# A change to a kernel

A Trainium2 kernel in Tile for eight cores. Each change is traced through the code before it is run; then its result is given, and at the end why.

## The inputs

From the reference program:

~~~python
D_MODEL = 2048
BATCH = 1
SEQ = 256
DEPTH = 1
CHUNK = 64
D_MIX = D_MODEL
D_ATTN = D_MIX // 2
D_POOL = D_MIX - D_ATTN
HEAD_DIM = 128
N_HEADS = D_ATTN // HEAD_DIM
POOL_WINDOWS = (2, 4, 8, 16)
N_POOL_GROUPS = len(POOL_WINDOWS)
POOL_GROUP_DIM = D_POOL // N_POOL_GROUPS
D_FF = ((8 * D_MODEL // 3 + 127) // 128) * 128
Q_BLOCK = 128
N_MOD = 9
D_IN_PROJ = 3 * D_ATTN + N_HEADS + D_POOL
EPS = 1e-6
kernel_name = "hybrid_fox_pool_macaron_block"
_drawn_inputs = setup_float32
def setup_float32(seed: int = 0) -> dict:
    key = jax.random.key(0)
    ks = jax.random.split(key, 20)
    L = DEPTH
    return {
        "x": _nrm(ks[0], (BATCH, SEQ, D_MODEL), 1.0),
        "c": _nrm(ks[1], (BATCH, D_MODEL), 1.0),
        "w_ada": _nrm(ks[2], (L, D_MODEL, N_MOD * D_MODEL), 0.5 * D_MODEL ** -0.5),
        "b_ada": _nrm(ks[3], (L, N_MOD * D_MODEL), 0.02),
        "ffn1_norm_g": 1.0 + _nrm(ks[4], (L, D_MODEL), 0.05),
        "ffn1_w_in": _nrm(ks[5], (L, D_MODEL, 2 * D_FF), D_MODEL ** -0.5),
        "ffn1_w_out": _nrm(ks[6], (L, D_FF, D_MODEL), D_FF ** -0.5),
        "mix_norm_g": 1.0 + _nrm(ks[7], (L, D_MODEL), 0.05),
        "w_in": _nrm(ks[8], (L, D_MODEL, D_IN_PROJ), D_MODEL ** -0.5),
        "b_forget": jax.random.uniform(ks[9], (L, N_HEADS), jnp.float32, 1.0, 4.0),
        "q_norm_g": 1.0 + _nrm(ks[10], (L, HEAD_DIM), 0.05),
        "k_norm_g": 1.0 + _nrm(ks[11], (L, HEAD_DIM), 0.05),
        "pool_w": _nrm(ks[12], (L, N_POOL_GROUPS, POOL_GROUP_DIM, POOL_GROUP_DIM), POOL_GROUP_DIM ** -0.5),
        "pool_scale": 1.0 + _nrm(ks[13], (L, D_POOL), 0.1),
        "w_out": _nrm(ks[14], (L, D_MIX, D_MODEL), D_MIX ** -0.5),
        "ffn2_norm_g": 1.0 + _nrm(ks[15], (L, D_MODEL), 0.05),
        "ffn2_w_in": _nrm(ks[16], (L, D_MODEL, 2 * D_FF), D_MODEL ** -0.5),
        "ffn2_w_out": _nrm(ks[17], (L, D_FF, D_MODEL), D_FF ** -0.5),
        "final_norm_g": 1.0 + _nrm(ks[18], (D_MODEL,), 0.05),
    }
def setup_float32(seed=0):
    import zlib
    import numpy as np
    out = dict(_drawn_inputs(seed))
    spreads = {}
    factors = {'b_ada': 2.884,
     'ffn1_norm_g': 7.48,
     'mix_norm_g': 5.109,
     'q_norm_g': 8.0,
     'k_norm_g': 8.0,
     'pool_scale': 2.864,
     'ffn2_norm_g': 7.303}
    for name, (base, spread) in spreads.items():
        noise = np.random.default_rng([zlib.crc32(name.encode()), seed]).standard_normal(out[name].shape)
        drawn = base * np.exp(spread * noise) if base else spread * noise
        out[name] = __import__('jax').numpy.asarray(drawn.astype(out[name].dtype))
    for name, factor in factors.items():
        out[name] = (out[name] * factor).astype(out[name].dtype)
    return out
def setup_inputs():
    return {k: jnp.asarray(v).astype(jnp.bfloat16) for k, v in setup_float32(0).items()}
~~~

## The kernel

This version passes the check below.

~~~python
import concourse.bass as bass
from concourse import mybir
BF = mybir.dt.bfloat16
F32 = mybir.dt.float32
I32 = mybir.dt.int32
AF = mybir.ActivationFunctionType
ALU = mybir.AluOpType
AX = mybir.AxisListType
GROUPS = [list(range(8))]
FF = 688
EPS = 1e-6
NEG = -1.0e30
KT = [(0, 115), (115, 115), (230, 115), (345, 115), (460, 114), (574, 114)]
CB = [(0, 256), (256, 256), (512, 176)]
AG_GROUPS = [[0, 1], [2], [3, 4], [5], [6, 7], [8]]
def input_shard_spec():
    a = ("core_a", "core_b", "hbm")
    return {
        "c": (None, a),
        "w_ada": (None, a, None),
        "ffn1_w_out": (None, a, None),
        "ffn2_w_out": (None, a, None),
        "b_forget": (None, a),
    }
def kernel(tc, ins, outs):
    nc = tc.nc
    out = outs[0]
    V, A, T, P = nc.vector, nc.scalar, nc.tensor, nc.gpsimd
    pid = nc.sync.partition_id()
    grp = pid // 2
    vpid = nc.vector.partition_id()
    vgrp = vpid // 2
    def mm(o, l, r, start, stop):
        return T.matmul(o, l, r, start=start, stop=stop)
    with tc.sbuf_pool(name="const", bufs=1) as cp, tc.sbuf_pool(
        name="wts", bufs=1
    ) as wp, tc.sbuf_pool(name="act", bufs=1) as ap_, tc.psum_pool(
        name="ps", bufs=1
    ) as pp:
        def bank(i, shape=(128, 512), dt=F32, name="bk"):
            return pp.tile(list(shape), dt, name=f"{name}{i}", tag=f"b{i}", bufs=1)
        gall = cp.tile([36, 9, 512], BF, name="gall")
        gath = [gall[:, g[0] : g[-1] + 1, :] for g in AG_GROUPS]
        wfall = cp.tile([128, 8, 2, 8], BF, name="wfall")
        rs = [cp.tile([128, 2048], BF, name=f"rs{h}") for h in range(2)]
        hz = [cp.tile([128, 128, 16], BF, name=f"hz{h}") for h in range(2)]
        ofull = [hz[h][:].rearrange("p t k -> p (t k)").rearrange("p (r f) -> p r f", r=8) for h in range(2)]
        shared = [gall[:], wfall[:]] + [t[:] for t in rs + hz]
        coll = tc.collective(replica_groups=GROUPS, shared_outs=shared, sems=29)
        cc = coll.__enter__()
        nsem = [0]
        def send(dst, src, acquire=None, **pat):
            sem = cc.sems[nsem[0]]
            nsem[0] += 1
            inc = cc.remote_dma_broadcast_einops(dst, src, remote_sem=sem, **pat)
            cc.wait_inc(sem, inc, acquire=[acquire if acquire is not None else dst])
        man = tc.manual_schedule()
        man.__enter__()
        wdmas = []
        small = []
        def sync_after(d, inst, why):
            tc.add_manual_dep(
                d.ins,
                inst.ins.name,
                mybir.DependencyInfo(mybir.DependencyClass.Sync, mybir.DependencyReason.DATA),
                reason=why,
            )
        def wdma(o, i, rate=330.0, hold=None):
            d = nc.sync.dma_start(out=o, in_=i)
            n = 2
            for v in o.shape:
                n *= v
            ahead, j = 0.0, len(wdmas) - 1
            while j >= 0 and ahead < 2.4:
                ahead += wdmas[j][1]
                j -= 1
            if j >= 0:
                sync_after(d, wdmas[j][0], "queue depth")
            if hold is not None:
                sync_after(d, hold, "an exchange goes first")
            wdmas.append((d, n / rate / 1e3))
            if small and (len(wdmas) <= 8 or len(wdmas) > 30):
                nc.sync.dma_start(**small.pop(0))
            return d
        xin, zns = [], []
        def load_x(h):
            t = wp.tile([128, 2048], BF, name=f"x{h}", tag="wo", bufs=6)
            zns.append(wp.tile([128, 2048], BF, name=f"zn{h}", tag="wo", bufs=6))
            for q in range(1 + h):
                n = 2048 // (1 + h)
                nc.sync.dma_start(
                    out=t[:, q * n : q * n + n],
                    in_=ins["x"][0, h * 128 : h * 128 + 128, q * n : q * n + n],
                )
            xin.append(t)
        ada_src = ins["w_ada"][0].rearrange("(k p) n -> p k n", p=128)
        ada_w = {}
        def load_ada(c, hold=None):
            t = wp.tile([128, 2, 2048], BF, name="ada", bufs=3)
            for q in range(4):
                wdma(
                    t[:, :, q * 512 : q * 512 + 512],
                    ada_src[:, :, c * 2048 + q * 512 : c * 2048 + q * 512 + 512],
                    hold=None if q else hold,
                )
            ada_w[c] = t
        def load_win(name, hold=None, at=1):
            src = ins[name][0].rearrange("(k p) (two n) -> p k two n", p=128, two=2)
            ts = []
            for k in range(16):
                t = wp.tile([128, 2, FF], BF, name="win", bufs=16)
                for a in range(2):
                    wdma(t[:, a, :], src[:, k, a, bass.ds(pid * FF, FF)], hold=hold if k == at and a == 0 else None)
                ts.append(t)
            return ts
        def load_wo(name, hold=None):
            src = ins[name][0]
            ts = []
            for i, (o, n) in enumerate(KT):
                t = wp.tile([128, 2048], BF, name="wo", bufs=6)
                for q in range(2):
                    wdma(
                        t[0:n, q * 1024 : q * 1024 + 1024],
                        src[o : o + n, q * 1024 : q * 1024 + 1024],
                        hold=None if i or q else hold,
                    )
                ts.append(t)
            return ts
        cv = cp.tile([2, 128], BF, name="cv")
        A.dma_start(out=cv[:], in_=ins["c"][0, :].rearrange("(k p) -> k p", p=128))
        load_x(0)
        wf = cp.tile([128, 2, 8], BF, name="wf")
        small.append(
            dict(
                out=wf[:],
                in_=ins["w_in"][0, bass.ds(pid * 256, 256), 3072:3080].rearrange("(k p) n -> p k n", p=128),
            )
        )
        vecs = cp.tile([51, 128], BF, name="vecs")
        for i, n in enumerate(["ffn1_norm_g", "mix_norm_g", "ffn2_norm_g"]):
            small.append(dict(out=vecs[i * 16 : i * 16 + 16, :], in_=ins[n][0, :].rearrange("(k p) -> k p", p=128)))
        bsrc = ins["b_ada"][0, :].rearrange("(c a f) -> a c f", c=9, a=4)
        small.append(dict(out=gall[32:36, :, :], in_=bsrc[:, :, :]))
        small.append(dict(out=vecs[48:49, :], in_=ins["q_norm_g"][0:1, :]))
        small.append(dict(out=vecs[49:50, :], in_=ins["k_norm_g"][0:1, :]))
        small.append(dict(out=vecs[50:51, :], in_=ins["pool_scale"][0:1, bass.ds(pid * 128, 128)]))
        load_ada(0)
        load_ada(1)
        load_x(1)
        xo = ap_.tile([128, 2048], BF, name="y", bufs=2)
        small.append(
            dict(
                out=xo[0:32, :],
                in_=ins["x"][0].rearrange("(h r) d -> h r d", h=2)[:, bass.ds(pid * 16, 16), :],
            )
        )
        bfg = cp.tile([128, 1], BF, name="bfg")
        small.append(dict(out=bfg[:], in_=ins["b_forget"][0:1, 0:1].to_broadcast([128, 1])))
        gfin = cp.tile([128, 256], BF, name="gfin")
        vi = cp.tile([128, 128], F32, name="vi")
        P.iota(vi[:], [[1, 128]], base=0, channel_multiplier=-1, allow_small_or_imprecise_dtypes=True)
        ri = cp.tile([36, 1], I32, name="ri")
        P.iota(ri[:], [[0, 1]], base=0, channel_multiplier=1)
        fi = cp.tile([128, 128], F32, name="fi")
        P.iota(fi[:], [[1, 128]], base=1, channel_multiplier=0, allow_small_or_imprecise_dtypes=True)
        vm = cp.tile([128, 128], I32, name="vm")
        P.iota(vm[:], [[1, 128]], base=128, channel_multiplier=-1)
        bi = cp.tile([128, 128], F32, name="bi")
        P.iota(bi[:], [[1, 8], [0, 16]], base=0, channel_multiplier=0, allow_small_or_imprecise_dtypes=True)
        ident = cp.tile([128, 128], BF, name="ident")
        V.tensor_scalar(ident[:], vi[:], 0.0, None, op0=ALU.is_equal)
        rif = cp.tile([36, 1], F32, name="rif")
        V.tensor_scalar(ri[:], ri[:], 3, None, op0=ALU.bitwise_and)
        V.tensor_copy(rif[:], ri[:])
        sel4 = cp.tile([36, 4], BF, name="sel4")
        V.tensor_scalar(sel4[:], fi[0:36, 0:4], -1.0, rif[:, 0:1], op0=ALU.add, op1=ALU.is_equal)
        epsb = cp.tile([128, 1], F32, name="epsb")
        V.memset(epsb[:], EPS)
        mhalf = cp.tile([128, 16], F32, name="mhalf")
        V.memset(mhalf[:], -0.5)
        def rsqrt_n(dst, src, n):
            m = ap_.tile([128, 2], F32, name="msm", bufs=2)
            w = src.shape[1]
            V.tensor_scalar(m[:, 0:w], src, n * EPS, None, op0=ALU.add)
            P.tensor_tensor(dst, m[:, 0:w], mhalf[:, 0:w], op=ALU.pow)
        zT = [None, None]
        ssx = cp.tile([128, 2, 4], F32, name="ssx")
        def prep_x(h):
            ss = ssx[:, h, :]
            zn, x = zns[h], xin[h]
            if h:
                A.activation(zn[:], x[:], AF.Square, accum_out=ss[:, 2:3])
                rsqrt_n(ss[:, 3:4], ss[:, 2:3], 2048)
                return
            A.activation(zn[:, 0:1024], x[:, 0:1024], AF.Square, accum_out=ss[:, 0:1])
            V.scalar_tensor_tensor(
                zn[:, 1024:2048], x[:, 1024:2048], 1.0, x[:, 1024:2048],
                op0=ALU.mult, op1=ALU.mult, accum_out=ss[:, 1:2],
            )
            V.tensor_add(ss[:, 2:3], ss[:, 0:1], ss[:, 1:2])
            rsqrt_n(ss[:, 3:4], ss[:, 2:3], 2048)
            scale_x(0)
        def scale_x(h):
            for g in range(2):
                c = slice(g * 1024, g * 1024 + 1024)
                V.tensor_scalar(zns[h][:, c], xin[h][:, c], ssx[:, h, 3:4], 2048.0**0.5, op0=ALU.mult, op1=ALU.mult)
        wz = cp.tile([128, 512], BF, name="wz")
        V.memset(wz[:], 0.5)
        def warm(n, b):
            pw = bank(b, name="warm")
            for _ in range(n):
                mm(pw[:], ident[:], wz[:], True, True)
        def prep_T(h, banks):
            ts = [bank(b, (128, 8, 128), BF, "zT") for b in banks]
            for k in range(16):
                T.transpose(ts[k % 2][:, k // 2, :], zns[h][:, k * 128 : k * 128 + 128], ident[:])
            zT[h] = ts
        pc = bank(5, (128, 2), BF, "pc")
        T.transpose(pc[:], cv[:], ident[0:2, 0:2])
        cact = cp.tile([128, 2], F32, name="cact")
        A.activation(cact[:], pc[:], AF.Silu)
        cb = cp.tile([128, 2, 32], BF, name="cb")
        A.activation(cb[:], cact[:].unsqueeze(2).to_broadcast([128, 2, 32]), AF.Copy)
        warm(8, 2)
        prep_x(0)
        prep_T(0, (6, 7))
        parts = {}
        chunk_of = {c: (i, j) for i, g in enumerate(AG_GROUPS) for j, c in enumerate(g)}
        def ada_mm(c, b, later=False):
            i, j = chunk_of[c]
            if j == 0:
                parts[i] = cp.tile([128, 2, 512], BF, name="part", bufs=2)
            pa = bank(b, name="pa")
            for k in range(2):
                for a in range(4):
                    last = T.matmul(
                        pa[32 * a : 32 * a + 32, :],
                        cb[:, k, :],
                        ada_w[c][:, k, a * 512 : a * 512 + 512],
                        start=k == 0,
                        stop=k == 1,
                        tile_position=(0, 32 * a),
                    )
            def finish(eng=A):
                if eng is A:
                    d = A.activation(parts[i][:, j, :], pa[:], AF.Copy)
                else:
                    d = V.tensor_copy(parts[i][:, j, :], pa[:])
                if j == len(AG_GROUPS[i]) - 1:
                    send(
                        gath[i][0:32, :, :].rearrange("p c f -> p (c f)"),
                        parts[i][0:128:32, 0 : j + 1, :].rearrange("p c f -> p (c f)"),
                        acquire=gath[i][0:32, :, :],
                        repeat="R a f -> S (R a) f",
                    )
                return d
            if later:
                return finish
            d = finish(V if c == 0 else A)
            return d if c > 1 else last
        ada_mm(0, 0)
        warm(3, 2)
        last = ada_mm(1, 1)
        send(
            wfall[:].rearrange("p r k n -> p r (k n)"),
            wf[:].rearrange("p k n -> p (k n)"),
            acquire=wfall[:],
            repeat="R p f -> S p R f",
        )
        win1 = load_win("ffn1_w_in", hold=last)
        pv = bank(5, (128, 51), BF, "pv")
        T.transpose(pv[:], vecs[:], ident[0:51, 0:51])
        gcol = cp.tile([128, 51], F32, name="gcol")
        V.tensor_copy(gcol[:], pv[:])
        prep_x(1)
        modc = cp.tile([128, 9, 16], F32, name="modc")
        def mods(i, b):
            g = AG_GROUPS[i]
            pm = bank(b, (128, 3, 16), F32, "pm")
            for j, c in enumerate(g):
                for q in range(4):
                    mm(pm[:, j, q:16:4], gath[i][:, j, q * 128 : q * 128 + 128], sel4[:], True, True)
            for j, c in enumerate(g):
                if c % 3 == 0:
                    V.tensor_copy(modc[:, c, :], pm[:, j, :])
                elif c % 3 == 1:
                    s = c // 3
                    V.scalar_tensor_tensor(
                        modc[:, c, :], pm[:, j, :], 1.0, gcol[:, s * 16 : s * 16 + 16],
                        op0=ALU.add, op1=ALU.mult,
                    )
                else:
                    V.tensor_scalar(modc[:, c, :], pm[:, j, :], 1.0 if c == 5 else 0.5, None, op0=ALU.mult)
        warm(8, 0)
        mods(0, 2)
        h1 = [hz[h][:].rearrange("p t k -> p (t k)").rearrange("p (k t) -> p k t", k=16) for h in range(2)]
        def modulate(h):
            for k in range(16):
                src = zT[h][k % 2][:, k // 2, :]
                if k % 2 == 0:
                    V.tensor_scalar(
                        h1[h][:, k, :], src, modc[:, 1, k : k + 1], modc[:, 0, k : k + 1],
                        op0=ALU.mult, op1=ALU.add,
                    )
                else:
                    A.activation(
                        h1[h][:, k, :], src, AF.Identity,
                        scale=modc[:, 1, k : k + 1], bias=modc[:, 0, k : k + 1],
                    )
        modulate(0)
        scale_x(1)
        wo1 = load_wo("ffn1_w_out")
        load_ada(2)
        x32 = cp.tile([128, 2, 16, 16], F32, name="x32")
        def own_x(b):
            px = bank(b, (128, 16, 32), BF, "px")
            for k in range(16):
                T.transpose(px[:, k, :], xo[0:32, k * 128 : k * 128 + 128], ident[0:32, 0:32])
            V.tensor_copy(x32[:], px[:].rearrange("p k (h t) -> p h t k", h=2))
        def ffn_in(pw, lhs, w, k):
            for (o, n), p in zip(CB, pw):
                mm(p[:, 0 : 2 * n], lhs(k), w[k][:, :, o : o + n], k == 0, k == 15)
        def ffn_tail(pw, lhs, w, k0=13):
            for (o, n), p in zip(CB, pw):
                for k in range(k0, 16):
                    mm(p[:, 0 : 2 * n], lhs(k), w[k][:, :, o : o + n], False, k == 15)
        def ffn_act(pw):
            a = ap_.tile([128, FF], BF, name="actv", bufs=2)
            for (o, n), p in zip(CB, pw):
                s = ap_.tile([128, 256], F32, name="silu", bufs=2)
                A.activation(s[:, 0:n], p[:, 0:n], AF.Silu)
                V.tensor_mul(a[:, o : o + n], s[:, 0:n], p[:, n : 2 * n])
            return a
        def ffn_T1(a, b):
            pt = bank(b, (128, 3, 128), BF, "pt")
            aT = ap_.tile([128, 6, 128], BF, name="actT", bufs=2)
            for i in range(3):
                o, n = KT[i]
                T.transpose(pt[0:n, i, :], a[:, o : o + n], ident[:])
            A.activation(aT[0:115, 0:3, :], pt[0:115], AF.Copy)
            return aT
        def ffn_T2(a, aT, b):
            pt = bank(b, (128, 3, 128), BF, "pt")
            for i in range(3, 6):
                o, n = KT[i]
                T.transpose(pt[0:n, i - 3, :], a[:, o : o + n], ident[:])
            V.tensor_copy(aT[0:114, 4:6, :], pt[0:114, 1:3, :])
            V.tensor_copy(aT[0:115, 3, :], pt[0:115, 0, :])
        def evac(y, j, p):
            c = slice(j * 512, j * 512 + 512)
            if j % 2:
                return V.tensor_copy(y[:, c], p)
            return A.activation(y[:, c], p, AF.Copy)
        def y_tile():
            return ap_.tile([128, 2048], BF, name="y", bufs=2)
        def rs_send(h, y, i):
            c = slice(i * 1024, i * 1024 + 1024)
            send(rs[h][:, c], y[:, c], rearrange="R (S t) f -> S (R t) f", sizes={"t": 16})
        sel16 = cp.tile([128, 16], BF, name="sel16")
        ones = cp.tile([128, 128], F32, name="ones")
        identf = cp.tile([128, 128], F32, name="identf")
        def view(bk):
            return bk[:, 0:256].rearrange("p (t k) -> p t k", k=16)
        def chain1(h, s, bk, E=V):
            t = ap_.tile([128, 16, 16], F32, name="t3", bufs=1)
            q = ap_.tile([128, 16, 16], F32, name="sq", bufs=2)
            r = ap_.tile([128, 16], F32, name="red", bufs=2)
            ps = view(bk)
            for k in range(16):
                mm(ps[:, :, k], rs[h][:, k * 128 : k * 128 + 128], sel16[:], True, True)
            V.tensor_mul(t[:], ps, modc[:, 3 * s + 2, :].unsqueeze(1).to_broadcast([128, 16, 16]))
            E.tensor_add(x32[:, h], x32[:, h], t[:])
            E.tensor_mul(q[:], x32[:, h], x32[:, h])
            def reduce():
                V.tensor_reduce(r[:], q[:], axis=AX.X, op=ALU.add)
                return r
            return reduce() if E is V else reduce
        bc = lambda c: modc[:, c, :].unsqueeze(1).to_broadcast([128, 16, 16])
        def chain2(h, s, bk, r, scaled=True, E=V):
            mm(bk[:, 256:272], ones[:], r[:], True, True)
            m = ap_.tile([128, 16], F32, name="msq", bufs=2)
            V.tensor_scalar(m[:], bk[:, 256:272], 1.0 / 2048, EPS, op0=ALU.mult, op1=ALU.add)
            rr = ap_.tile([128, 16], F32, name="rr", bufs=2)
            P.tensor_tensor(rr[:], m[:], mhalf[:], op=ALU.pow)
            xs = ap_.tile([128, 16, 16], F32, name="xs", bufs=2)
            if scaled:
                E.tensor_mul(xs[:], x32[:, h], bc(3 * s + 4))
            return rr, xs, scaled
        def chain3(h, s, rr, xs, scaled, E=V, later=False):
            hl = ap_.tile([128, 16, 16], BF, name="hl", bufs=2)
            if not scaled:
                E.tensor_mul(xs[:], x32[:, h], bc(3 * s + 1))
            E.tensor_mul(xs[:], xs[:], rr[:].unsqueeze(2).to_broadcast([128, 16, 16]))
            E.tensor_add(hl[:], xs[:], bc(3 * s))
            def go():
                send(
                    hz[h][:].rearrange("p t k -> p (t k)").rearrange("p (r f) -> p r f", r=8),
                    hl[:].rearrange("p t k -> p (t k)"),
                    acquire=hz[h][:],
                    repeat="R p f -> S p R f",
                )
            if later:
                return go
            go()
        lh1 = [lambda k, h=h: h1[h][:, k, :] for h in range(2)]
        lhh = [lambda k, h=h: hz[h][:, :, k] for h in range(2)]
        wA = [bank(i, name="w") for i in (0, 1, 2)]
        wB = None
        kb = 0
        for k in range(16):
            ffn_in(wA, lh1[0], win1, k)
            if k == 3:
                prep_T(1, (3, 4))
                modulate(1)
            if k in (7, 9, 11, 13):
                if wB is None:
                    wB = [bank(i, name="w") for i in (3, 4, 5)]
                ffn_in(wB, lh1[1], win1, kb)
                kb += 1
        wu = wp.tile([128, 16, 257], BF, name="wu")
        V.tensor_copy(
            wu[:, :, 256:257], wfall[:].rearrange("p r k n -> p (r k) n")[:, :, bass.ds(vpid, 1)]
        )
        aA = ffn_act(wA)
        V.tensor_scalar(vm[:], vm[:], 15, None, op0=ALU.bitwise_and)
        V.tensor_scalar(sel16[:], vm[:, 0:16], 0.0, None, op0=ALU.is_equal)
        V.memset(ones[:], 1.0)
        V.tensor_scalar(identf[:], vi[:], 0.0, None, op0=ALU.is_equal)
        s2 = cp.tile([128, 128], F32, name="s2")
        V.tensor_scalar(s2[:], vm[:], 0.0, None, op0=ALU.is_equal)
        def fill1(n):
            nonlocal kb
            for _ in range(n):
                if kb < 16:
                    ffn_in(wB, lh1[1], win1, kb)
                    kb += 1
        fill1(3)
        aTA = ffn_T1(aA, 7)
        fill1(1)
        ffn_T2(aA, aTA, 6)
        fill1(1)
        own_x(7)
        oA = [bank(i, name="o") for i in (0, 1, 2, 6)]
        def out_k(o, aT, w, k, js=range(4)):
            n = KT[k][1]
            for j in js:
                last = mm(o[j][:], aT[0:n, k, :], w[k][0:n, j * 512 : j * 512 + 512], k == 0, k == 5)
            return last
        for k in range(4):
            out_k(oA, aTA, wo1, k)
        load_ada(3)
        load_ada(4)
        yA = y_tile()
        for j in range(4):
            out_k(oA, aTA, wo1, 4, [j])
            out_k(oA, aTA, wo1, 5, [j])
            evac(yA, j, oA[j][:])
            if j % 2:
                rs_send(0, yA, j // 2)
        fill1(1)
        ada_mm(2, 7)
        fill1(16)
        aB = ffn_act(wB)
        ada_mm(3, 7)
        mods(1, 0)
        cA = bank(6, name="chain")
        rA = chain1(0, 0, cA)
        ada_mm(4, 1)
        aTB = ffn_T1(aB, 0)
        ffn_T2(aB, aTB, 2)
        warm(4, 3)
        rrA = chain2(0, 0, cA, rA, scaled=False)
        wqkv = wp.tile([128, 16, 3, 128], BF, name="wqkv")
        msrc = ins["w_in"][0].rearrange("(k p) n -> p k n", p=128)
        qsrc = ins["w_in"][0][:, 0:3072].rearrange("(k p) (three n) -> p k three n", p=128, three=3)
        for k in range(0, 16, 4):
            for i in range(3):
                wdma(wqkv[:, k : k + 4, i, :], qsrc[:, k : k + 4, i, bass.ds(pid * 128, 128)], 180.0)
            wdma(wu[:, k : k + 4, 0:256], msrc[:, k : k + 4, bass.ds(grp * 256 + 3080, 256)])
        load_ada(5)
        wpool = wp.tile([128, 2, 128], BF, name="wpool")
        wdma(
            wpool[:],
            ins["pool_w"][0].rearrange("g (i c) d -> c (g i) d", i=2)[
                :, bass.ds(grp * 2, 2), bass.ds((pid % 2) * 128, 128)
            ],
        )
        wmo = wp.tile([128, 2, 2048], BF, name="wmo", bufs=1)
        for i in range(2):
            for q in range(2):
                wdma(
                    wmo[:, i, q * 1024 : q * 1024 + 1024],
                    ins["w_out"][0, bass.ds(pid * 128 + i * 1024, 128), q * 1024 : q * 1024 + 1024],
                )
        def out_j(y, h, aT, w, j, b):
            o = bank(b, name="o")
            for k in range(6):
                n = KT[k][1]
                mm(o[:], aT[0:n, k, :], w[k][0:n, j * 512 : j * 512 + 512], k == 0, k == 5)
            evac(y, j, o[:])
        scr = cp.tile([128, 1], F32, name="scr")
        def exp_table():
            A.activation(scr[:], epsb[:], AF.Exp)
        yB = y_tile()
        out_j(yB, 1, aTB, wo1, 0, 3)
        mods(2, 5)
        chain3(0, 1, *rrA)
        out_j(yB, 1, aTB, wo1, 1, 4)
        rs_send(1, yB, 0)
        out_j(yB, 1, aTB, wo1, 2, 3)
        out_j(yB, 1, aTB, wo1, 3, 4)
        rs_send(1, yB, 1)
        exp_table()
        warm(3, 0)
        tri = cp.tile([128, 2, 128], BF, name="tri")
        V.tensor_scalar(tri[:, 0, :], vi[:], 0.0, None, op0=ALU.is_ge)
        V.memset(tri[:, 1, :], 1.0)
        cmask = cp.tile([128, 128], BF, name="cmask")
        V.tensor_scalar(cmask[:], vi[:], 0.0, NEG, op0=ALU.is_gt, op1=ALU.mult)
        nb = cp.tile([128, 1], F32, name="nb")
        V.tensor_copy(nb[:], bfg[:])
        gk = cp.tile([128, 1], F32, name="gk")
        V.tensor_scalar(gk[:], gcol[:, 49:50], 128.0**0.5, None, op0=ALU.mult)
        wt = cp.tile([128, 4], F32, name="wt")
        for g in range(4):
            V.memset(wt[:, g : g + 1], float(2 << g))
        wc = cp.tile([128, 3], F32, name="wc")
        V.tensor_copy(wc[:, 0:1], wt[:, bass.ds(vgrp, 1)])
        V.reciprocal(wc[:, 1:2], wc[:, 0:1])
        V.tensor_scalar(wc[:, 2:3], wc[:, 0:1], -128.0, None, op0=ALU.add)
        band = cp.tile([128, 3, 128], BF, name="band")
        bt = cp.tile([128, 2, 128], F32, name="bt")
        V.tensor_scalar(bt[:, 0, :], vi[:], wc[:, 0:1], None, op0=ALU.is_lt)
        V.scalar_tensor_tensor(bt[:, 0, :], vi[:], 0.0, bt[:, 0, :], op0=ALU.is_ge, op1=ALU.mult)
        V.scalar_tensor_tensor(band[:, 1, :], bt[:, 0, :], wc[:, 1:2], ident[:], op0=ALU.mult, op1=ALU.subtract)
        V.tensor_scalar(bt[:, 1, :], fi[:], wc[:, 0:1], None, op0=ALU.min)
        V.reciprocal(bt[:, 1, :], bt[:, 1, :])
        V.tensor_mul(bt[:, 0, :], bt[:, 0, :], bt[:, 1, :])
        V.tensor_sub(band[:, 0, :], bt[:, 0, :], ident[:])
        V.tensor_scalar(band[:, 2, :], vi[:], wc[:, 2:3], wc[:, 1:2], op0=ALU.is_lt, op1=ALU.mult)
        kT = cp.tile([128, 2, 128], BF, name="kT")
        vv = cp.tile([128, 2, 128], BF, name="vv")
        uu = cp.tile([128, 2, 256], BF, name="uu")
        nlf = cp.tile([128, 2, 2, 128], BF, name="nlf")
        def qkvu_banks(b0, b1):
            return bank(b0, name="pq"), bank(b1, (128, 257), F32, "pu")
        def qkvu(h, pq, pu, k0, k1):
            for k in range(k0, k1):
                mm(pq[:, 0:384], lhh[h](k), wqkv[:, k, :, :].rearrange("p a f -> p (a f)"), k == 0, k == 15)
                mm(pu[:], lhh[h](k), wu[:, k, :], k == 0, k == 15)
        def attn1(h, pq, pu):
            ss = ap_.tile([128, 4], F32, name="ssq", bufs=2)
            junk = ap_.tile([128, 2, 128], F32, name="junk", bufs=2)
            z = ap_.tile([128, 8], F32, name="zf", bufs=2)
            for i in range(2):
                A.activation(junk[:, i, :], pq[:, i * 128 : i * 128 + 128], AF.Square, accum_out=ss[:, i : i + 1])
            V.tensor_scalar(z[:, 0:1], pu[:, 256:257], nb[:, 0:1], -1.0, op0=ALU.add, op1=ALU.mult)
            V.scalar_tensor_tensor(z[:, 1:2], z[:, 0:1], -1.0, z[:, 0:1], op0=ALU.mult, op1=ALU.max)
            rsqrt_n(ss[:, 2:4], ss[:, 0:2], 128)
            A.activation(z[:, 2:3], z[:, 1:2], AF.Exp, scale=-1.0)
            A.activation(z[:, 2:3], z[:, 2:3], AF.Ln, bias=1.0)
            A.activation(z[:, 4:5], z[:, 0:1], AF.Exp, scale=0.0)
            qk = ap_.tile([128, 2, 128], BF, name="qk", bufs=2)
            V.tensor_scalar(qk[:, 0, :], pq[:, 0:128], ss[:, 2:3], None, op0=ALU.mult)
            V.tensor_scalar(qk[:, 1, :], pq[:, 128:256], ss[:, 3:4], None, op0=ALU.mult)
            yield
            V.scalar_tensor_tensor(z[:, 3:4], z[:, 0:1], 0.0, z[:, 2:3], op0=ALU.max, op1=ALU.add)
            V.tensor_copy(nlf[:, h, 0, :], z[:, 3:4].to_broadcast([128, 128]))
            yield qk, z
        def attn2(h, qk, z, pq, pu, b, bk):
            pt = [bank(i, (128, 128), BF, "pqt") for i in (b, bk)]
            for i in range(2):
                T.transpose(pt[i][:], qk[:, i, :], ident[:])
            qT = ap_.tile([128, 128], BF, name="qT", bufs=2)
            V.tensor_scalar(qT[:], pt[0][:], gcol[:, 48:49], None, op0=ALU.mult)
            V.tensor_scalar(kT[:, h, :], pt[1][:], gk[:, 0:1], None, op0=ALU.mult)
            A.activation(uu[:, h, :], pu[:, 0:256], AF.Copy)
            V.tensor_sub(nlf[:, h, 1, :], z[:, 3:4].to_broadcast([128, 128]), nlf[:, h, 0, :])
            V.tensor_copy(vv[:, h, :], pq[:, 256:384])
            return qT
        def attn3(h, qT, b):
            n = h + 1
            N = 128 * n
            S = bank(b, (128, 256), F32, "S")
            tr2 = tri[:].rearrange("p a b -> p (a b)")
            mm(S[:, 0:N], qT[:], kT[:, 0:n, :].rearrange("p a b -> p (a b)"), True, False)
            mm(S[:, N - 128 : N], ident[:], cmask[:], False, False)
            for lo in range(2):
                if h:
                    mm(S[:, 128:256], nlf[:, 1, lo, :], tri[:, 0, :], False, False)
                mm(S[:, 0:N], nlf[:, 0, lo, :], tr2[:, 0:N], False, lo == 1)
            st = ap_.tile([128, 4], F32, name="st", bufs=2)
            V.tensor_reduce(st[:, 0:1], S[:, 0:N], axis=AX.X, op=ALU.max, negate=True)
            pr = ap_.tile([128, 256], F32, name="pr", bufs=1)
            A.activation(pr[:, 0:N], S[:, 0:N], AF.Exp, bias=st[:, 0:1], accum_out=st[:, 1:2])
            V.reciprocal(st[:, 2:3], st[:, 1:2])
            pn = ap_.tile([128, 2, 128], BF, name="pn", bufs=2)
            V.tensor_scalar(pn[:, 0:n, :].rearrange("p a b -> p (a b)"), pr[:, 0:N], st[:, 2:3], None, op0=ALU.mult)
            return pn
        def pool1(h, mixT, b1, b2, between=lambda: None):
            pp1 = bank(b1, (128, 2, 128), F32, "pp1")
            for i in range(2):
                mm(pp1[:, i, :], uu[:, h, i * 128 : i * 128 + 128], band[:, h, :], True, h == 0)
                if h:
                    mm(pp1[:, i, :], uu[:, 0, i * 128 : i * 128 + 128], band[:, 2, :], False, True)
            pT = ap_.tile([128, 2, 128], BF, name="pT", bufs=2)
            A.activation(pT[:], pp1[:], AF.Copy)
            between()
            pp2 = bank(b2, (128, 128), F32, "pp2")
            for i in range(2):
                mm(pp2[:], wpool[:, i, :], pT[:, i, :], i == 0, i == 1)
            A.activation(mixT[:, 1, :], pp2[:], AF.Copy, scale=gcol[:, 50:51])
        def attn4(h, pn, b1):
            n = h + 1
            ppt = bank(b1, (128, 2, 128), BF, "ppt")
            for i in range(n):
                T.transpose(ppt[:, i, :], pn[:, i, :], ident[:])
            pnT = ap_.tile([128, 2, 128], BF, name="pnT", bufs=2)
            V.tensor_copy(pnT[:, 0:n, :], ppt[:, 0:n, :])
            return pnT
        def attn5(h, pnT, mixT, b2):
            n = h + 1
            po = bank(b2, (128, 128), F32, "po")
            for i in range(n):
                mm(po[:], vv[:, i, :], pnT[:, i, :], i == 0, i == n - 1)
            V.tensor_copy(mixT[:, 0, :], po[:])
        def mix_out(h, mixT, banks):
            y = y_tile()
            for j in range(4):
                o = bank(banks[j % len(banks)], name="o")
                for k in (1, 0):
                    mm(o[:], mixT[:, k, :], wmo[:, k, j * 512 : j * 512 + 512], k == 1, k == 0)
                last = evac(y, j, o[:])
                if j % 2:
                    rs_send(h, y, j // 2)
            return last
        def mix_tile():
            return ap_.tile([128, 2, 128], BF, name="mixT", bufs=2)
        xf = cp.tile([128, 2, 256], F32, name="xf")
        def rows_copy(h):
            xc = ap_.tile([128, 2, 8, 16], F32, name="xc", bufs=1)
            P.tensor_copy(xc[:], x32[:, h].rearrange("p t (b j) -> p j b t", j=2))
            return xc
        def rows_mm(h, xc, b):
            pr = bank(b, (128, 256), F32, "rows")
            for j in range(2):
                mm(pr[:, j * 128 : j * 128 + 128], xc[:, j].rearrange("p b t -> p (b t)"), identf[:], True, True)
            V.tensor_copy(xf[:, h, :], pr[:])
        pqA, puA = qkvu_banks(0, 1)
        qkvu(0, pqA, puA, 0, 16)
        load_ada(6)
        load_ada(7)
        a1 = attn1(0, pqA, puA)
        next(a1)
        cB = bank(6, name="chain")
        reduceB = chain1(1, 0, cB, P)
        qkA, zA = next(a1)
        pqB, puB = qkvu_banks(3, 2)
        warm(4, 4)
        qTA = attn2(0, qkA, zA, pqA, puA, 4, 7)
        rB = reduceB()
        pnA = attn3(0, qTA, 0)
        ada_mm(5, 5)
        rrB = chain2(1, 0, cB, rB, E=P)
        send_hB = chain3(1, 1, *rrB, E=P, later=True)
        mA = mix_tile()
        pool1(0, mA, 4, 7, lambda: warm(3, 5))
        ptA = attn4(0, pnA, 4)
        warm(1, 5)
        attn5(0, ptA, mA, 1)
        mix_out(0, mA, (0, 4, 5, 7))
        send_hB()
        mods(3, 1)
        ada_mm(6, 6)
        warm(2, 0)
        last = ada_mm(7, 5)
        win2 = load_win("ffn2_w_in", last, 0)
        warm(4, 0)
        cA = bank(6, name="chain")
        rA = chain1(0, 1, cA)
        warm(4, 0)
        qkvu(1, pqB, puB, 0, 2)
        mods(4, 7)
        rrA = chain2(0, 1, cA, rA)
        chain3(0, 2, *rrA)
        qkvu(1, pqB, puB, 2, 16)
        b1 = attn1(1, pqB, puB)
        next(b1)
        qkB, zB = next(b1)
        xcA = rows_copy(0)
        warm(4, 1)
        qTB = attn2(1, qkB, zB, pqB, puB, 5, 4)
        pnB = attn3(1, qTB, 5)
        mB = mix_tile()
        wA = [bank(i, name="w") for i in (0, 1, 2)]
        ffA = lambda *ks: [ffn_in(wA, lhh[0], win2, k) for k in ks]
        pool1(1, mB, 7, 3, lambda: ffA(0, 1))
        ptB = attn4(1, pnB, 7)
        ffA(2)
        attn5(1, ptB, mB, 4)
        last = mix_out(1, mB, (5, 7, 3, 4))
        wo2 = load_wo("ffn2_w_out", last)
        ffA(3, 4)
        rows_mm(0, xcA, 5)
        ffA(5, 6, 7)
        A.activation(scr[:], epsb[:], AF.Silu)
        ffA(8)
        cB = bank(6, name="chain")
        rB = chain1(1, 1, cB)
        load_ada(8)
        for b in range(8):
            nc.sync.dma_start(
                out=gfin[b * 16 : b * 16 + 16, :],
                in_=ins["final_norm_g"][b * 256 : b * 256 + 256].unsqueeze(0).to_broadcast([16, 256]),
            )
        ffA(9, 10, 11)
        rrB = chain2(1, 1, cB, rB)
        chain3(1, 2, *rrB)
        ffA(12)
        xcB = rows_copy(1)
        ffn_tail(wA, lhh[0], win2)
        aA = ffn_act(wA)
        warm(2, 5)
        aTA = ffn_T1(aA, 7)
        ffn_T2(aA, aTA, 6)
        kb = 0
        wB = [bank(i, name="w") for i in (3, 4, 5)]
        def fill2(n):
            nonlocal kb
            for _ in range(n):
                if kb < 13:
                    ffn_in(wB, lhh[1], win2, kb)
                    kb += 1
                elif kb == 13:
                    ffn_tail(wB, lhh[1], win2)
                    kb = 16
        def out_j(y, aT, w, j, b):
            o = bank(b, name="o")
            for k in range(6):
                n = KT[k][1]
                mm(o[:], aT[0:n, k, :], w[k][0:n, j * 512 : j * 512 + 512], k == 0, k == 5)
            c = slice(j * 512, j * 512 + 512)
            if j % 2:
                A.activation(y[:, c], o[:], AF.Copy)
            else:
                V.tensor_copy(y[:, c], o[:])
        def fin_send(h, y, i):
            send(
                rs[h][64 * i : 64 * i + 64, :].rearrange("p (r f) -> p r f", r=8),
                y[:, i * 1024 : i * 1024 + 1024],
                acquire=rs[h][64 * i : 64 * i + 64, :],
                rearrange="R (S t) (b f) -> S (b t) R f", sizes={"t": 16, "b": 4},
            )
        selg = cp.tile([36, 2, 128], BF, name="selg")
        rg = cp.tile([36, 2], F32, name="rg")
        for hf in range(2):
            V.tensor_scalar(rg[:, hf : hf + 1], rif[:], 2.0, float(hf), op0=ALU.mult, op1=ALU.add)
            V.tensor_scalar(selg[:, hf, :], bi[0:36, :], rg[:, hf : hf + 1], None, op0=ALU.is_equal)
        gate = cp.tile([128, 256], F32, name="gate")
        def gate_rows(b):
            pg = bank(b, (128, 256), F32, "pg")
            for hf in range(2):
                mm(pg[:], selg[:, hf, :], gath[5][:, 0, hf * 256 : hf * 256 + 256], hf == 0, hf == 1)
            A.activation(gate[:], pg[:], AF.Copy, scale=0.5)
        yA = y_tile()
        for j in range(4):
            out_j(yA, aTA, wo2, j, (0, 1, 2, 7)[j])
            if j % 2:
                fin_send(0, yA, j // 2)
        def fin2(h, bk):
            for r in range(8):
                mm(bk[:, 0:256], ident[:], rs[h][:, r * 256 : r * 256 + 256], r == 0, r == 7)
            t = ap_.tile([128, 256], F32, name="t3", bufs=1)
            junk = ap_.tile([128, 256], F32, name="junk", bufs=2)
            ss = ap_.tile([128, 4], F32, name="ssf", bufs=2)
            V.tensor_mul(t[:], bk[:, 0:256], gate[:])
            V.tensor_add(xf[:, h, :], xf[:, h, :], t[:])
            V.scalar_tensor_tensor(
                junk[:], xf[:, h, :], 1.0, xf[:, h, :], op0=ALU.mult, op1=ALU.mult, accum_out=ss[:, 0:1]
            )
            return ss
        def fin3(h, bk, ss):
            mm(bk[:, 256:257], s2[:], ss[:, 0:1], True, True)
            if h:
                A.activation(ss[:, 2:3], bk[:, 256:257], AF.Sqrt, scale=1.0 / 2048, bias=epsb[:, 0:1])
                V.reciprocal(ss[:, 1:2], ss[:, 2:3])
            else:
                V.tensor_scalar(ss[:, 2:3], bk[:, 256:257], 1.0 / 2048, EPS, op0=ALU.mult, op1=ALU.add)
                P.tensor_tensor(ss[:, 1:2], ss[:, 2:3], mhalf[:, 0:1], op=ALU.pow)
            o = ap_.tile([128, 256], BF, name="on", bufs=2)
            V.scalar_tensor_tensor(o[:], xf[:, h, :], ss[:, 1:2], gfin[:], op0=ALU.mult, op1=ALU.mult)
            for i in range(2):
                send(
                    ofull[h][:, 4 * i : 4 * i + 4, :],
                    o[64 * i : 64 * i + 64, :],
                    repeat="R (b t) f -> S (R t) b f", sizes={"t": 16},
                )
        def fin4(h):
            for q in range(2):
                c = slice(q * 1024, q * 1024 + 1024)
                (nc.scalar if h and q else nc.sync).dma_start(
                    out=out[0, h * 128 : h * 128 + 128, c],
                    in_=ofull[h][:, q * 4 : q * 4 + 4, :].rearrange("p b f -> p (b f)"),
                )
        fill2(3)
        ada_mm(8, 7)
        fill2(2)
        rows_mm(1, xcB, 0)
        fill2(2)
        gate_rows(1)
        bkA = bank(6, name="fin")
        ssA = fin2(0, bkA)
        fill2(4)
        fin3(0, bkA, ssA)
        fill2(16)
        fin4(0)
        aB = ffn_act(wB)
        warm(2, 1)
        aTB = ffn_T1(aB, 7)
        warm(2, 1)
        ffn_T2(aB, aTB, 6)
        A.activation(scr[:], epsb[:], AF.Sqrt)
        yB = y_tile()
        for j in range(4):
            out_j(yB, aTB, wo2, j, (3, 4)[j % 2])
            if j % 2:
                fin_send(1, yB, j // 2)
        warm(12, 1)
        bkB = bank(0, name="fin")
        ssB = fin2(1, bkB)
        fin3(1, bkB, ssB)
        fin4(1)
        man.__exit__(None, None, None)
        coll.__exit__(None, None, None)
~~~

## The check

Each version is built for the chip and then run in the instruction-level simulator with its race detector on. The run must end, and the outputs must be finite and agree with the reference within bounds. A version can fail by a data race, a semaphore race, a deadlock, NaN or inf, wrong values, a read of memory that it has not written, or a refusal by the build. The simulator fills memory that was never written with NaN and refuses most reads of bytes that still belong to an earlier tile. Tile gives a tile its slot at its first write; tiles of one tag take their slots in the order in which the code first writes them, while other ready work may be reordered; a deadlock over slots is found when the kernel is built.

## Change 1, to the kernel above

~~~diff
--- before.py
+++ after.py
@@ -356,6 +356,7 @@
         def rs_send(h, y, i):
             c = slice(i * 1024, i * 1024 + 1024)
             send(rs[h][:, c], y[:, c], rearrange="R (S t) f -> S (R t) f", sizes={"t": 16})
+        scr = cp.tile([128, 1], F32, name="scr")
         sel16 = cp.tile([128, 16], BF, name="sel16")
         ones = cp.tile([128, 128], F32, name="ones")
         identf = cp.tile([128, 128], F32, name="identf")
@@ -376,22 +377,29 @@
                 return r
             return reduce() if E is V else reduce
         bc = lambda c: modc[:, c, :].unsqueeze(1).to_broadcast([128, 16, 16])
-        def chain2(h, s, bk, r, scaled=True, E=V):
-            mm(bk[:, 256:272], ones[:], r[:], True, True)
+        def chain2(h, s, bk, r, table, E=V):
+            xs = ap_.tile([128, 16, 16], F32, name="xs", bufs=2)
+            rr = ap_.tile([128, 16], F32, name="rr", bufs=2)
             m = ap_.tile([128, 16], F32, name="msq", bufs=2)
-            V.tensor_scalar(m[:], bk[:, 256:272], 1.0 / 2048, EPS, op0=ALU.mult, op1=ALU.add)
-            rr = ap_.tile([128, 16], F32, name="rr", bufs=2)
-            P.tensor_tensor(rr[:], m[:], mhalf[:], op=ALU.pow)
-            xs = ap_.tile([128, 16, 16], F32, name="xs", bufs=2)
-            if scaled:
-                E.tensor_mul(xs[:], x32[:, h], bc(3 * s + 4))
-            return rr, xs, scaled
-        def chain3(h, s, rr, xs, scaled, E=V, later=False):
+            if table:
+                mm(bk[:, 256:272], ones[:], r[:], True, True)
+                if s is not None:
+                    E.tensor_mul(xs[:], x32[:, h], bc(3 * s + 4))
+                A.activation(m[:], bk[:, 256:272], AF.Sqrt, scale=1.0 / 2048, bias=epsb[:, 0:1])
+                V.reciprocal(rr[:], m[:])
+                return rr[:], xs
+            mm(bk[0:16, 256:257], r[:], ones[:, 0:1], True, True)
+            E.tensor_mul(xs[:], x32[:, h], bc(3 * s + 4))
+            V.tensor_scalar(m[0:16, 0:1], bk[0:16, 256:257], 1.0 / 2048, EPS, op0=ALU.mult, op1=ALU.add)
+            P.tensor_tensor(rr[0:16, 0:1], m[0:16, 0:1], mhalf[0:16, 0:1], op=ALU.pow)
+            def spread():
+                mm(bk[:, 272:288], rr[0:16, 0:1].to_broadcast([16, 128]), identf[0:16, 0:16], True, True)
+                return bk[:, 272:288], xs
+            return spread
+        def chain3(h, s, rr, xs, later=False):
             hl = ap_.tile([128, 16, 16], BF, name="hl", bufs=2)
-            if not scaled:
-                E.tensor_mul(xs[:], x32[:, h], bc(3 * s + 1))
-            E.tensor_mul(xs[:], xs[:], rr[:].unsqueeze(2).to_broadcast([128, 16, 16]))
-            E.tensor_add(hl[:], xs[:], bc(3 * s))
+            V.tensor_mul(xs[:], xs[:], rr.unsqueeze(2).to_broadcast([128, 16, 16]))
+            V.tensor_add(hl[:], xs[:], bc(3 * s))
             def go():
                 send(
                     hz[h][:].rearrange("p t k -> p (t k)").rearrange("p (r f) -> p r f", r=8),
@@ -461,6 +469,7 @@
         ada_mm(2, 7)
         fill1(16)
         aB = ffn_act(wB)
+        A.activation(scr[:], epsb[:], AF.Sqrt)
         ada_mm(3, 7)
         mods(1, 0)
         cA = bank(6, name="chain")
@@ -469,7 +478,7 @@
         aTB = ffn_T1(aB, 0)
         ffn_T2(aB, aTB, 2)
         warm(4, 3)
-        rrA = chain2(0, 0, cA, rA, scaled=False)
+        rrA = chain2(0, None, cA, rA, True)
         wqkv = wp.tile([128, 16, 3, 128], BF, name="wqkv")
         msrc = ins["w_in"][0].rearrange("(k p) n -> p k n", p=128)
         qsrc = ins["w_in"][0][:, 0:3072].rearrange("(k p) (three n) -> p k three n", p=128, three=3)
@@ -498,12 +507,12 @@
                 n = KT[k][1]
                 mm(o[:], aT[0:n, k, :], w[k][0:n, j * 512 : j * 512 + 512], k == 0, k == 5)
             evac(y, j, o[:])
-        scr = cp.tile([128, 1], F32, name="scr")
         def exp_table():
             A.activation(scr[:], epsb[:], AF.Exp)
         yB = y_tile()
         out_j(yB, 1, aTB, wo1, 0, 3)
         mods(2, 5)
+        V.tensor_mul(rrA[1][:], x32[:, 0], bc(4))
         chain3(0, 1, *rrA)
         out_j(yB, 1, aTB, wo1, 1, 4)
         rs_send(1, yB, 0)
@@ -559,14 +568,17 @@
             rsqrt_n(ss[:, 2:4], ss[:, 0:2], 128)
             A.activation(z[:, 2:3], z[:, 1:2], AF.Exp, scale=-1.0)
             A.activation(z[:, 2:3], z[:, 2:3], AF.Ln, bias=1.0)
+            A.activation(uu[:, h, :], pu[:, 0:256], AF.Copy)
             A.activation(z[:, 4:5], z[:, 0:1], AF.Exp, scale=0.0)
             qk = ap_.tile([128, 2, 128], BF, name="qk", bufs=2)
-            V.tensor_scalar(qk[:, 0, :], pq[:, 0:128], ss[:, 2:3], None, op0=ALU.mult)
-            V.tensor_scalar(qk[:, 1, :], pq[:, 128:256], ss[:, 3:4], None, op0=ALU.mult)
-            yield
+            V.tensor_mul(
+                qk[:], pq[:, 0:256].rearrange("p (a f) -> p a f", a=2),
+                ss[:, 2:4].unsqueeze(2).to_broadcast([128, 2, 128]),
+            )
             V.scalar_tensor_tensor(z[:, 3:4], z[:, 0:1], 0.0, z[:, 2:3], op0=ALU.max, op1=ALU.add)
             V.tensor_copy(nlf[:, h, 0, :], z[:, 3:4].to_broadcast([128, 128]))
-            yield qk, z
+            V.tensor_sub(nlf[:, h, 1, :], z[:, 3:4].to_broadcast([128, 128]), nlf[:, h, 0, :])
+            return qk, z
         def attn2(h, qk, z, pq, pu, b, bk):
             pt = [bank(i, (128, 128), BF, "pqt") for i in (b, bk)]
             for i in range(2):
@@ -574,11 +586,8 @@
             qT = ap_.tile([128, 128], BF, name="qT", bufs=2)
             V.tensor_scalar(qT[:], pt[0][:], gcol[:, 48:49], None, op0=ALU.mult)
             V.tensor_scalar(kT[:, h, :], pt[1][:], gk[:, 0:1], None, op0=ALU.mult)
-            A.activation(uu[:, h, :], pu[:, 0:256], AF.Copy)
-            V.tensor_sub(nlf[:, h, 1, :], z[:, 3:4].to_broadcast([128, 128]), nlf[:, h, 0, :])
-            V.tensor_copy(vv[:, h, :], pq[:, 256:384])
             return qT
-        def attn3(h, qT, b):
+        def attn3(h, qT, b, pq):
             n = h + 1
             N = 128 * n
             S = bank(b, (128, 256), F32, "S")
@@ -589,27 +598,31 @@
                 if h:
                     mm(S[:, 128:256], nlf[:, 1, lo, :], tri[:, 0, :], False, False)
                 mm(S[:, 0:N], nlf[:, 0, lo, :], tr2[:, 0:N], False, lo == 1)
+            yield
             st = ap_.tile([128, 4], F32, name="st", bufs=2)
             V.tensor_reduce(st[:, 0:1], S[:, 0:N], axis=AX.X, op=ALU.max, negate=True)
             pr = ap_.tile([128, 256], F32, name="pr", bufs=1)
             A.activation(pr[:, 0:N], S[:, 0:N], AF.Exp, bias=st[:, 0:1], accum_out=st[:, 1:2])
+            V.tensor_copy(vv[:, h, :], pq[:, 256:384])
             V.reciprocal(st[:, 2:3], st[:, 1:2])
             pn = ap_.tile([128, 2, 128], BF, name="pn", bufs=2)
             V.tensor_scalar(pn[:, 0:n, :].rearrange("p a b -> p (a b)"), pr[:, 0:N], st[:, 2:3], None, op0=ALU.mult)
-            return pn
-        def pool1(h, mixT, b1, b2, between=lambda: None):
+            yield pn
+        def pool1(h, mixT, b1, b2):
             pp1 = bank(b1, (128, 2, 128), F32, "pp1")
             for i in range(2):
                 mm(pp1[:, i, :], uu[:, h, i * 128 : i * 128 + 128], band[:, h, :], True, h == 0)
                 if h:
                     mm(pp1[:, i, :], uu[:, 0, i * 128 : i * 128 + 128], band[:, 2, :], False, True)
+            yield
             pT = ap_.tile([128, 2, 128], BF, name="pT", bufs=2)
             A.activation(pT[:], pp1[:], AF.Copy)
-            between()
+            yield
             pp2 = bank(b2, (128, 128), F32, "pp2")
             for i in range(2):
                 mm(pp2[:], wpool[:, i, :], pT[:, i, :], i == 0, i == 1)
             A.activation(mixT[:, 1, :], pp2[:], AF.Copy, scale=gcol[:, 50:51])
+            yield
         def attn4(h, pn, b1):
             n = h + 1
             ppt = bank(b1, (128, 2, 128), BF, "ppt")
@@ -624,7 +637,7 @@
             for i in range(n):
                 mm(po[:], vv[:, i, :], pnT[:, i, :], i == 0, i == n - 1)
             V.tensor_copy(mixT[:, 0, :], po[:])
-        def mix_out(h, mixT, banks):
+        def mix_out(h, mixT, banks, between=lambda: None):
             y = y_tile()
             for j in range(4):
                 o = bank(banks[j % len(banks)], name="o")
@@ -633,6 +646,8 @@
                 last = evac(y, j, o[:])
                 if j % 2:
                     rs_send(h, y, j // 2)
+                if j == 1:
+                    between()
             return last
         def mix_tile():
             return ap_.tile([128, 2, 128], BF, name="mixT", bufs=2)
@@ -650,26 +665,32 @@
         qkvu(0, pqA, puA, 0, 16)
         load_ada(6)
         load_ada(7)
-        a1 = attn1(0, pqA, puA)
-        next(a1)
-        cB = bank(6, name="chain")
-        reduceB = chain1(1, 0, cB, P)
-        qkA, zA = next(a1)
+        qkA, zA = attn1(0, pqA, puA)
         pqB, puB = qkvu_banks(3, 2)
         warm(4, 4)
         qTA = attn2(0, qkA, zA, pqA, puA, 4, 7)
+        cB = bank(6, name="chain")
+        reduceB = chain1(1, 0, cB, P)
+        mA = mix_tile()
+        sA, uA = attn3(0, qTA, 1, pqA), pool1(0, mA, 4, 7)
+        next(sA)
+        next(uA)
+        evac5 = ada_mm(5, 5, later=True)
+        pnA = next(sA)
+        next(uA)
         rB = reduceB()
-        pnA = attn3(0, qTA, 0)
-        ada_mm(5, 5)
-        rrB = chain2(1, 0, cB, rB, E=P)
-        send_hB = chain3(1, 1, *rrB, E=P, later=True)
-        mA = mix_tile()
-        pool1(0, mA, 4, 7, lambda: warm(3, 5))
+        warm(1, 5)
+        next(uA)
         ptA = attn4(0, pnA, 4)
-        warm(1, 5)
+        spreadB = chain2(1, 0, cB, rB, False, E=P)
+        evac5()
         attn5(0, ptA, mA, 1)
-        mix_out(0, mA, (0, 4, 5, 7))
-        send_hB()
+        def finB():
+            sends.append(chain3(1, 1, *spreadB(), later=True))
+        sends = []
+        mix_out(0, mA, (0, 4, 5, 7), finB)
+        A.activation(scr[:], epsb[:], AF.Sqrt)
+        sends[0]()
         mods(3, 1)
         ada_mm(6, 6)
         warm(2, 0)
@@ -679,22 +700,27 @@
         cA = bank(6, name="chain")
         rA = chain1(0, 1, cA)
         warm(4, 0)
-        qkvu(1, pqB, puB, 0, 2)
+        qkvu(1, pqB, puB, 0, 1)
         mods(4, 7)
-        rrA = chain2(0, 1, cA, rA)
+        qkvu(1, pqB, puB, 1, 4)
+        rrA = chain2(0, 1, cA, rA, True)
+        exp_table()
         chain3(0, 2, *rrA)
-        qkvu(1, pqB, puB, 2, 16)
-        b1 = attn1(1, pqB, puB)
-        next(b1)
-        qkB, zB = next(b1)
+        qkvu(1, pqB, puB, 4, 16)
+        qkB, zB = attn1(1, pqB, puB)
         xcA = rows_copy(0)
         warm(4, 1)
         qTB = attn2(1, qkB, zB, pqB, puB, 5, 4)
-        pnB = attn3(1, qTB, 5)
         mB = mix_tile()
+        sB, uB = attn3(1, qTB, 5, pqB), pool1(1, mB, 7, 3)
+        next(sB)
+        next(uB)
+        pnB = next(sB)
+        next(uB)
         wA = [bank(i, name="w") for i in (0, 1, 2)]
         ffA = lambda *ks: [ffn_in(wA, lhh[0], win2, k) for k in ks]
-        pool1(1, mB, 7, 3, lambda: ffA(0, 1))
+        ffA(0, 1)
+        next(uB)
         ptB = attn4(1, pnB, 7)
         ffA(2)
         attn5(1, ptB, mB, 4)
@@ -714,9 +740,9 @@
                 in_=ins["final_norm_g"][b * 256 : b * 256 + 256].unsqueeze(0).to_broadcast([16, 256]),
             )
         ffA(9, 10, 11)
-        rrB = chain2(1, 1, cB, rB)
-        chain3(1, 2, *rrB)
+        spreadB = chain2(1, 1, cB, rB, False)
         ffA(12)
+        chain3(1, 2, *spreadB())
         xcB = rows_copy(1)
         ffn_tail(wA, lhh[0], win2)
         aA = ffn_act(wA)
~~~

### Trace

Step 1. Hunks, in order.
- `scr` moves earlier; same const tile.
- `chain2` takes `table`. The table path does a Sqrt on ScalarE; the other path puts a [16,1] sum at columns 256:257 and returns `spread`, which writes columns 272:288 of the same bank.
- `chain3` loses `E` and `scaled`; `rr` may now be a PSUM slice.
- A Sqrt table touch follows `aB`; `chain2(0, None, cA, rA, True)`; a multiply of `rrA[1]` after `mods(2, 5)`.
- `attn1` becomes a plain function and holds the `uu` copy, a fused `qk` multiply and the second `nlf` half. `attn2` loses three instructions; `attn3` becomes a generator, takes `pq` and copies `vv`.
- `pool1` becomes a generator; `mix_out` gets `between`.
- The half-0 attention is reordered: S in bank 1, `evac5 = ada_mm(5, 5, later=True)`, `warm(1, 5)`, `evac5()` later, `finB` inside `mix_out`.
- The half-1 attention and the second chains are reordered in the same way.

Step 2. `scr`. Its first use is now `A.activation(scr[:], epsb[:], AF.Sqrt)` after `aB`. The tile call sits beside `sel16`, before that line, and `epsb` is set by a memset near the start. The name and the bytes are in order.

Step 3. Is the table path of `chain2` correct? `ones` [128,128] as stationary and `r` [128,16] as moving give a [128,16] sum on every partition. `Sqrt(sum/2048 + eps)` goes to `m`, and the reciprocal goes to `rr`. For the first call `s` is None, so `xs` is not written there. `V.tensor_mul(rrA[1][:], x32[:, 0], bc(4))` writes it after `mods(2, 5)`, which writes chunks 3 and 4 of `modc`, and before `chain3`. With s = 0, `3*s+4` is 4, and `chain3(0, 1)` adds `bc(3)`. This agrees with the old arithmetic.

Step 4. Is the other path correct? The stationary `r` [128,16] and moving `ones[:, 0:1]` give [16,1] in partitions 0 to 15: one sum per token. The pow works on `rr[0:16, 0:1]`, in SBUF, so GpSimd touches no PSUM. `spread` has K = 16 and M = 128; out[p, n] = sum over k of rr[k]·identf[k, n] = rr[n]. Columns 256:257 and 272:288 lie in a 512-column fp32 bank. Each matmul there is start and stop, so clearing the bank's bits loses no partial sum. `chain3` multiplies `xs` in SBUF by one PSUM operand, which stays inside the limit of one PSUM tensor input that the Trainium skill gives in "PSUM — Partial Sum Buffer". The values hold.

Step 5. `attn1`. `qk` multiplies PSUM [128,2,128] by `ss[:, 2:4]` broadcast; again one PSUM input. `uu` is copied from `pu[:, 0:256]` before `pool1` reads it. `nlf` part 1 follows part 0 and z[:, 3:4]. `vv` is copied in the second leg of `attn3`, ahead of `attn5`. No consumer runs ahead of its producer in the code.

Step 6. Banks of half 0, in order of first write. `pqA` is in bank 0, `puA` in bank 1; `warm(4, 4)` uses 4; `pt` uses 4 and 7; `cB` uses 6. S takes bank 1: the last readers of `puA` are in `attn1`, already past. `pp1` takes bank 4 after `qT` has read `pt[0]`. `pqA` in bank 0 is read by the `vv` copy, before `mix_out` takes bank 0. Bank 5 remains.

Step 7. Bank 5: who reads `pa` before the next tile of tag b5 is written? `evac5 = ada_mm(5, 5, later=True)` does `pa = bank(b, name="pa")` and eight matmuls, then returns `finish` without running it. The only read of `pa` is `A.activation(parts[i][:, j, :], pa[:], AF.Copy)` inside `finish`, at `evac5()`. Between them stands `warm(1, 5)`, whose `pw = bank(b, name="warm")` has tag b5 with `bufs=1` and is written by `mm(pw[:], ...)`. So `pw` needs the one slot that `pa` holds, and `pa` is released only after all its accessors, `evac5()` included.

Step 8. Does another order let `evac5` go first? The lines between, in the code's order, are:
- TensorE: `pa` matmuls, `warm(1, 5)`, two `pp2` matmuls from the third `next(uA)`, `attn4` transpose, `chain2` matmul.
- ScalarE: the Exp from `next(sA)`, the `pT` copy, the copy `A.activation(mixT[:, 1, :], pp2[:], ...)`, then `evac5`'s copy.

If each engine keeps this order, the `pw` matmul waits for `evac5`'s copy. That copy sits behind the `pp2` copy on ScalarE, a strict FIFO. The `pp2` copy waits for the `pp2` matmuls, and these sit behind `pw` on TensorE, whose matmuls stay in program order according to "TensorE: Matmul & The Clock Gate". The cycle closes: pw → evac5 → pp2 copy → pp2 matmul → pw. The kernel enters `tc.manual_schedule()`, whose name and placement suggest the written order is kept; its definition is not printed. Were ready work free to pass `warm`, the `pp2` work and `evac5` could go ahead and the slot would come free.

Step 9. Could the slot be taken without waiting? Then `evac5` would read bytes owned by `pw`, which is also a failure, but the release on all accessors makes waiting the mechanism.

Step 10. Remaining places. `finB` runs after j = 1 in `mix_out`; `sends[0]()` follows the list append. The 29 semaphores are drawn by `nsem` at the same count of sends, since none was added. `parts` uses two slots: index 3 is written in `evac5`, index 4 later, after `mods(3, 1)`. In half 1, `pqB` in bank 3 is read for `vv` by the second `next(sB)`, before `pp2` takes bank 3. `puB` in bank 2 is finished within `attn1`, before `wA` writes bank 2. `cB` in bank 6 is read by `chain3(1, 2, *spreadB())` before `bkA` or `ffn_T2` takes bank 6. These cause no wait on a later line.

Step 11. Weighing. The arithmetic and the moved reads stand up. One place does not: `warm(1, 5)` asks for bank 5 while its single slot belongs to `pa`, whose only read comes after work queued behind that `warm`. Under the written order the build should meet a slot deadlock. The doubt is only whether the scheduler may carry the later work past `warm`. The forecast is a deadlock found when the kernel is built.

Verdict before the run: it deadlocks (chance of passing: 8 in 100).

### Result

The version deadlocked.

~~~text
concourse.bass_interp.DeadlockException: Deadlock detected!
Tile warm5_954 (needed by I-955, InstMatmult from kernel.py::34) is waiting for a slot of tag 'b5' of pool 'ps' (bufs=1); all of that tag's slots are held by pa5_934.
If the tiles on a line above must be live at the same time, raise bufs= for their tag or give some of them another tag.
Core 0, ins I-957, InstMatmult from kernel.py::34 deadlocked waiting for instruction I-955, InstMatmult from kernel.py::34 to start in instruction I-957
Core 0, ins I-958, InstMatmult from kernel.py::34 deadlocked waiting for instruction I-957, InstMatmult from kernel.py::34 to start in instruction I-958
Core 0, ins I-959, InstActivation from kernel.py::624 deadlocked waiting for instruction I-958, InstMatmult from kernel.py::34 to complete in instruction I-959
Core 0, ins I-961, InstMatmult from kernel.py::630 deadlocked waiting for instruction I-958, InstMatmult from kernel.py::34 to start in instruction I-961
Core 0, ins I-963, InstTensorCopy from kernel.py::632 deadlocked waiting for instruction I-961, InstMatmult from kernel.py::630 to complete in instruction I-963
Core 0, ins I-967, InstMatmult from kernel.py::34 deadlocked waiting for instruction I-961, InstMatmult from kernel.py::630 to start in instruction I-967
Core 0, ins I-969, InstTensorScalarPtr from kernel.py::393 deadlocked waiting for instruction I-967, InstMatmult from kernel.py::34 to complete in instruction I-969
Core 0, ins I-969, InstTensorScalarPtr from kernel.py::393 deadlocked waiting for instruction I-963, InstTensorCopy from kernel.py::632 to start in instruction I-969
Core 0, ins I-970, InstTensorTensor from kernel.py::394 deadlocked waiting for instruction I-969, InstTensorScalarPtr from kernel.py::393 to complete in instruction I-970
Core 0, ins I-971, InstActivation from kernel.py::246 deadlocked waiting for instruction I-959, InstActivation fr
~~~

## Trying a fix

Steps 7 and 8 found it. `warm5_954`, needed by I-955, is `warm(1, 5)`; `pa5_934` holds b5. I-957 and I-958 are the `pp2` matmuls, I-959 their copy; I-971, where the message is cut, is likely `evac5()`'s copy. Bank 0 suits `warm`, since `pqA` is already finished.

~~~diff
--- before.py
+++ after.py
@@ -680,5 +680,5 @@
         next(uA)
         rB = reduceB()
-        warm(1, 5)
+        warm(1, 0)
         next(uA)
         ptA = attn4(0, pnA, 4)
~~~

Bank 0 belongs to `pqA`, whose last read, the `vv` copy, is written in the second `next(sA)`, before `warm`. That copy waits for nothing behind `warm`, and `mix_out` takes bank 0 only later, so no cycle remains and `pa` keeps bank 5 until `evac5()`. No send, semaphore or byte is added. The remaining risk is a second fault in the untested tail, such as the broadcast stationary operand in `spread` or the reordered half 1. Chance of passing: 88 in 100.

The patched version passed the check.

The run confirms that the warm-up may take bank 0 once `pqA` has had its last read, and that no second fault lay behind the deadlock; the patched version was not run on a chip. The patch cures the fault. The postponed `evac5()` stays, so no part of the change is given up. The warm-up now waits for the `vv` copy instead of for `evac5()`. The risk seen in `spread` and the reordered half 1 did not show.

## Why change 1 failed

The deciding rule comes from `bufs=1` and the message: a slot is freed only when all accessors of its tile are done, a read that is written later included, and inside `tc.manual_schedule()` the written order of each engine is kept. In the kernel before the change, `ada_mm(5, 5)` ran `finish` at once, ahead of the next bank-5 warm-up in `warm(3, 5)`, so nothing that freed the slot stood behind that warm-up.

On a chip. The build stops while the instructions are being ordered, so no program exists and nothing reaches a chip.

The trace in hindsight. Steps 7 and 8 decided it. Step 8 left open whether `tc.manual_schedule()` keeps the written order, since its definition is not printed; the result bears out that it does here. Step 9's alternative, an early reuse of the slot, is also settled: the tile waits.

Step 10 is false in "The 29 semaphores are drawn by `nsem`". 29 is the `sems=29` given to `tc.collective`; the sends recount to 27: six gathers, one for `wf`, eight from `rs_send`, four from `chain3`, four from `fin_send` and four from `fin3`. The count is unchanged by the edit, as the step says. The patched version keeps every other place the trace closed.

To carry over. When a change postpones the evacuation of a one-slot PSUM tile, list every tile of that tag first written before the postponed read, and check whether the read queues behind, or depends on, work that itself waits for that tile.
